# Sharing the evacuation of the broadcast mixer-norm gain between VectorE and ScalarE, and moving the load of its source to the ScalarE DMA queue

A Trainium2 kernel in raw Bass, reviewed for correctness before it was run.

## The reference

~~~python
import jax, jax.numpy as jnp
from jax import lax
import numpy as np
D_MODEL = 1024
BATCH = 1
SEQ = 1024
DEPTH = 1
D_MIX = D_MODEL
D_CONV = D_MIX // 2
N_CONV_HEADS = 8
CONV_WIDTH = 31
D_POOL = D_MIX - D_CONV
POOL_WINDOWS = (2, 4, 8, 16)
N_POOL_GROUPS = len(POOL_WINDOWS)
POOL_GROUP_DIM = D_POOL // N_POOL_GROUPS
D_IN = 2 * D_CONV + D_POOL
D_FF = 2816
FFN_CONV_WIDTH = 3
EPS = 1e-6
kernel_name = "hybrid_conformer_pool_convffn_block"
def _rmsnorm(x, g):
    xf = x.astype(jnp.float32)
    y = xf * lax.rsqrt(jnp.mean(xf * xf, axis=-1, keepdims=True) + EPS)
    return (y * g.astype(jnp.float32)).astype(x.dtype)
def _layernorm(x, g, b):
    xf = x.astype(jnp.float32)
    mu = jnp.mean(xf, axis=-1, keepdims=True)
    xc = xf - mu
    var = jnp.mean(xc * xc, axis=-1, keepdims=True)
    y = xc * lax.rsqrt(var + EPS) * g.astype(jnp.float32) + b.astype(jnp.float32)
    return y.astype(x.dtype)
def _causal_dwconv(x, w, b):
    k, c = w.shape
    y = lax.conv_general_dilated(
        x, w[:, None, :].astype(x.dtype), window_strides=(1,),
        padding=((k - 1, 0),), dimension_numbers=("NWC", "WIO", "NWC"),
        feature_group_count=c)
    return y + b
def _conformer_conv_mixer(a_val, a_gate, conv_w, conv_b, ln_g, ln_b):
    h = a_val * jax.nn.sigmoid(a_gate)
    h = _causal_dwconv(h, conv_w, conv_b)
    h = _layernorm(h, ln_g, ln_b)
    return jax.nn.silu(h)
def _multiscale_pool_mixer(xb, pool_w, pool_scale):
    bsz, s, _ = xb.shape
    xg = xb.reshape(bsz, s, N_POOL_GROUPS, POOL_GROUP_DIM).astype(jnp.float32)
    cs = jnp.cumsum(xg, axis=1)
    pos = jnp.arange(1, s + 1, dtype=jnp.float32)
    outs = []
    for gi, w in enumerate(POOL_WINDOWS):
        c = cs[:, :, gi]
        lag = jnp.pad(c[:, : s - w], ((0, 0), (w, 0), (0, 0)))
        cnt = jnp.minimum(pos, float(w))[None, :, None]
        outs.append((c - lag) / cnt - xg[:, :, gi])
    d = jnp.stack(outs, axis=2).astype(xb.dtype)
    y = jnp.einsum("bsgc,gcd->bsgd", d, pool_w).reshape(bsz, s, D_POOL)
    return y * pool_scale
def setup_inputs(seed: int = 0) -> dict:
    key = jax.random.key(seed)
    ks = jax.random.split(key, 17)
    f32 = jnp.float32
    L = DEPTH
    def nrm(k, shape, scale):
        return jax.random.normal(k, shape, f32) * scale
    return {
        "x": jax.random.normal(ks[0], (BATCH, SEQ, D_MODEL), f32),
        "norm_mix_g": 1.0 + nrm(ks[1], (L, D_MODEL), 0.05),
        "w_in": nrm(ks[2], (L, D_MODEL, D_IN), D_MODEL ** -0.5),
        "conv_a_w": nrm(ks[3], (L, CONV_WIDTH, D_CONV), CONV_WIDTH ** -0.5),
        "conv_a_b": nrm(ks[4], (L, D_CONV), 0.02),
        "ln_a_g": 1.0 + nrm(ks[5], (L, D_CONV), 0.05),
        "ln_a_b": nrm(ks[6], (L, D_CONV), 0.02),
        "pool_w": nrm(ks[7], (L, N_POOL_GROUPS, POOL_GROUP_DIM, POOL_GROUP_DIM), POOL_GROUP_DIM ** -0.5),
        "pool_scale": 1.0 + nrm(ks[8], (L, D_POOL), 0.1),
        "w_out": nrm(ks[9], (L, D_MIX, D_MODEL), D_MIX ** -0.5),
        "norm_ffn_g": 1.0 + nrm(ks[10], (L, D_MODEL), 0.05),
        "w_up": nrm(ks[11], (L, D_MODEL, 2 * D_FF), D_MODEL ** -0.5),
        "conv_f_w": nrm(ks[12], (L, FFN_CONV_WIDTH, D_FF), FFN_CONV_WIDTH ** -0.5),
        "conv_f_b": nrm(ks[13], (L, D_FF), 0.02),
        "w_down": nrm(ks[14], (L, D_FF, D_MODEL), D_FF ** -0.5),
        "norm_final_g": 1.0 + nrm(ks[15], (D_MODEL,), 0.05),
    }
def reference(x, norm_mix_g, w_in, conv_a_w, conv_a_b, ln_a_g, ln_a_b, pool_w,
              pool_scale, w_out, norm_ffn_g, w_up, conv_f_w, conv_f_b, w_down,
              norm_final_g):
    for l in range(DEPTH):
        h = _rmsnorm(x, norm_mix_g[l])
        proj = h @ w_in[l]
        a_val, a_gate, b_in = jnp.split(proj, [D_CONV, 2 * D_CONV], axis=-1)
        ya = _conformer_conv_mixer(a_val, a_gate, conv_a_w[l], conv_a_b[l],
                                   ln_a_g[l], ln_a_b[l])
        yb = _multiscale_pool_mixer(b_in, pool_w[l], pool_scale[l])
        x = x + jnp.concatenate([ya, yb], axis=-1) @ w_out[l]
        h = _rmsnorm(x, norm_ffn_g[l])
        gate, val = jnp.split(h @ w_up[l], 2, axis=-1)
        gate = _causal_dwconv(gate, conv_f_w[l], conv_f_b[l])
        x = x + (jax.nn.silu(gate) * val) @ w_down[l]
    return _rmsnorm(x, norm_final_g)
_drawn_inputs = setup_inputs
def setup_inputs(seed=0):
    import zlib
    import numpy as np
    out = dict(_drawn_inputs(seed))
    spreads = {}
    factors = {'conv_a_b': 3.925, 'ln_a_b': 7.258, 'conv_f_b': 6.64}
    for name, (base, spread) in spreads.items():
        noise = np.random.default_rng([zlib.crc32(name.encode()), seed]).standard_normal(out[name].shape)
        drawn = base * np.exp(spread * noise) if base else spread * noise
        out[name] = __import__('jax').numpy.asarray(drawn.astype(out[name].dtype))
    for name, factor in factors.items():
        out[name] = (out[name] * factor).astype(out[name].dtype)
    return out
~~~

## The kernel before

This version passed the check below.

Parts that the change does not touch are left out, as marked.

~~~python
from contextlib import ExitStack
import concourse.bass as bass
from concourse import mybir
P = 128
BANK = 512
F32 = mybir.dt.float32
F32R = mybir.dt.float32r
ALU = mybir.AluOpType
ACT = mybir.ActivationFunctionType
def hybrid_block(nc, x, norm_mix_g, w_in, conv_a_w, conv_a_b, ln_a_g, ln_a_b, pool_w, pool_scale,
                 w_out, norm_ffn_g, w_up, conv_f_w, conv_f_b, w_down, norm_final_g, out):
    _, SEQ, D = x.shape
    DEPTH, TAPS, D_CONV = conv_a_w.shape
    GROUPS, GDIM = pool_w.shape[1:3]
    D_FF = w_down.shape[1]
    FTAPS = conv_f_w.shape[1]
    WINDOWS = (2, 4, 8, 16)
    EPS = 1e-6
    KT = D // P
    TT = SEQ // P
    HALF = SEQ // 2
    HT = TT // 2
    CT = D_CONV // P
    FT = D_FF // P
    CHUNKS = FT // 2
# ... lines 26 to 39 left out
    CONV_SLOT = 3
    SLOT, J = {}, {}
    SLOTS = {
# ... lines 43 to 51 left out
    PE_ORDER = [
# ... lines 53 to 64 left out
    J_CONST, J_GAIN = J["const",], J["gain",]
    J_T1, J_OUT, J_T2 = ([J[kind, m] for m in range(TT)] for kind in ("t1", "out", "t2"))
    J_IN = [J["in", n] for n in range(2 * CT + GROUPS)]
    J_POOL = [J["pool", n] for n in range(GROUPS)]
    J_LN, J_BACK = ([[J[kind, h, b] for b in range(2)] for h in range(2)] for kind in ("ln", "back"))
    FACTORS = 7
    REST = (T1, T2, T3, T4, B22)
    LAST = CHUNKS - 1
    BLOCKS = [("up", 0, B11), ("up", 1, B11), ("up", 0, B21), ("up", 1, B21)]
# ... lines 74 to 82 left out
    STREAM = [key for i in range(LAST) for key in mixed(i)]
# ... lines 84 to 94 left out
    BLOCK = {key: n for n, key in enumerate(BLOCKS)}
    FIRST_LO = 4
    RING_W = 6
    EARLY = RING_W + 2
# ... lines 99 to 116 left out
    IN_COLS = (0, D_CONV, W2, D_CONV + W2, 2 * D_CONV + W2, 2 * D_CONV)
    OUT_ROWS = (0, 2, 6, 4)
    U_OUT = len(IN_COLS)
    U_FFN = U_OUT + len(OUT_ROWS)
    W_SLOT = (0, 1, 2, 0, 1, 2, 0, 1, 2, 3)
    POOL_UNITS = 3
    def half_count(q, t):
        return 2 * t + q + 1 if q < 2 else 2 * q + t + 1
    with ExitStack() as ctx:
        def sb(name, shape, dt=F32):
            return ctx.enter_context(nc.sbuf_tensor(name, shape, dt))
        def sem(name):
            return ctx.enter_context(nc.semaphore(name))
        ROWS = TAPS + 4
        BIAS, LN_G, LN_B, SCALE = range(TAPS, ROWS)
        HEAD = (TAPS + 1) * CT
        FROWS = (FTAPS + 1) * FT
        REST_ROWS = FROWS + (ROWS - TAPS - 1) * CT
        RING = 8
        def shared(name, shape, dt):
            with nc.sbuf_tensor(name, shape, dt) as view:
                pass
            return view
        act_hi = sb("act_hi", [P, KT, SEQ], F32R)
        act_lo_f = shared("act_lo_f", [P, KT, SEQ], F32)
        act_lo = sb("act_lo", [P, KT, SEQ], F32R)
        with ExitStack() as mixer:
            def early(name, shape, dt=F32):
                return mixer.enter_context(nc.sbuf_tensor(name, shape, dt))
# ... lines 146 to 149 left out
            with nc.sbuf_tensor("pw_hi", [P, GROUPS, P], F32R) as pw_hi:
                with nc.sbuf_tensor("pw_lo", [P, GROUPS, P], F32R) as pw_lo:
                    pass
            gain = early("gain", [P, D])
            prod = early("prod", [P, RING, HALF])
            conv = early("conv", [P, 2, CT, HALF])
# ... lines 156 to 169 left out
        with nc.sbuf_tensor("last_hi", [P, SEQ], F32R) as last_hi:
            with nc.sbuf_tensor("unused", [P, SEQ], F32):
                with nc.sbuf_tensor("junk", [P, 2, SEQ], F32) as junk:
# ... lines 173 to 191 left out
        edge = sb("edge", [P, WINDOWS[-1]])
        gain_part = sb("gain_part", [P, KT])
        eps = sb("eps", [P, 1])
        warm = sb("warm", [P, 1])
        warm_end = sb("warm_end", [P, 1])
        IN, FFN, FINAL, LN = range(4)
# ... lines 198 to 218 left out
        def factor_raw(f, k):
            low, high = slice(0, HALF), slice(HALF, SEQ)
            return {B11: gate_raw(f)[:, low], T1: gate_raw(f)[:, low], T2: gate_raw(f)[:, low],
                    T3: value_raw(f)[:, low], B21: gate_raw(f)[:, high], T4: gate_raw(f)[:, high],
# ... lines 223 to 242 left out
            return s12_f[:, 0, :] if f == 0 else s12_f[:, 1, :] if f % 2 else a11_lo_f[:, :]
        def gv_bufs(f):
            if f % 2 == 0:
                return last_hi[:, :], even[:, :], even_f[:, :]
            return odd_hi[:, :], odd[:, :], odd_f[:, :]
        WHOLE = (FT - 2, FT - 1)
        def part_operand(k):
            low, high = slice(0, HALF), slice(HALF, SEQ)
            return {0: (a11_hi[:, :], a11_lo[:, :]), 1: (s12_hi[:, 1, :], s12[:, 1, :]),
                    2: (s34_hi[:, 0, :], s34[:, 0, :]), 3: (odd_hi[:, high], odd[:, high]),
                    4: (odd_hi[:, low], odd[:, low]), 5: (s12_hi[:, 0, :], s12[:, 0, :]),
                    6: (s34_hi[:, 1, :], s34[:, 1, :])}[k]
        PART_INTO = ((0, 0), (0, 1), (1, 1), (1, 0), (0, 0), (1, 1), (0, 1))
        PART_BEFORE = (4, 6, 5, 3, 0, 2, 1)
        slot = [ctx.enter_context(nc.psum_tensor(f"slot{s}", [P, 2 * BANK], F32)) for s in range(4)]
        def slot_of(n):
            return slot[SLOT[n]]
        consts_loaded = sem("consts_loaded")
        pool_w_loaded = sem("pool_w_loaded")
        gain_part_loaded = sem("gain_part_loaded")
        gain_made = sem("gain_made")
        gain_loaded = sem("gain_loaded")
        half_loaded = [sem(f"half_loaded{n}") for n in range(4)]
        x_loaded = [sem(f"x_loaded{m}") for m in range(TT)]
        raw_loaded = [sem(f"raw_loaded{b}") for b in range(2)]
        stored = [sem(f"stored{b}") for b in range(4)]
        ident_ready = sem("ident_ready")
        small_ready = sem("small_ready")
        pe_done = sem("pe_done")
        chan_ready = sem("chan_ready")
        hi_done = sem("hi_done")
        lo_done = sem("lo_done")
        lo_pool_done = sem("lo_pool_done")
        pw_done = sem("pw_done")
        squares_done = sem("squares_done")
        std_done = sem("std_done")
        rstd_done = sem("rstd_done")
        normed = sem("normed")
        act_hi_done = sem("act_hi_done")
        act_lo_done = sem("act_lo_done")
        gate_half_done = sem("gate_half_done")
        sig_half_done = sem("sig_half_done")
        u_half_done = sem("u_half_done")
# ... lines 286 to 363 left out
        POOL_TILES = (2, TT - 3)
        def out_count(m):
            return sum(k not in POOL_TILES for k in range(m + 1))
        HI_PIECES = [
# ... lines 368 to 372 left out
        LO_PIECES = [
# ... lines 374 to 378 left out
        HI_DONE = {piece: n + 1 for n, piece in enumerate(HI_PIECES)}
        LO_DONE = {piece: n + 1 for n, piece in enumerate(LO_PIECES)}
        JOINED = {(0, 0): 1, (0, 1): 1, (1, 0): 2, (1, 1): 2, (2, 0): 3, (2, 1): 3, (3, 0): 4, (3, 1): 4}
        LIGHT = {(0, 0): 5, (0, 1): 20, (1, 0): 11, (2, 0): 11, (1, 1): 12, (3, 0): 10, (2, 1): 14, (3, 1): 14}
        FIRST_TAPS = [(0, 0), (0, 1), (1, 0), (1, 1), (2, 0), (2, 1), (3, 0), (3, 1)]
        PRODUCTS = [
# ... lines 385 to 395 left out
        ADDS = [
# ... lines 397 to 412 left out
        WINDOW_STEPS = [sum(2 * (k + 1) for k in range(g, GROUPS)) for g in range(GROUPS)]
        read = {J_CONST: (chan_ready, 2), J_GAIN: (gain_made, 1)}
        def t1_low(m, parts=(0, 1)):
            return max(LO_DONE["t1", m, r] for r in parts) if m < HT else LO_DONE["t1", m]
# ... lines 417 to 425 left out
                read[J_BACK[h][b]] = (act_lo_done, max(LO_DONE["ya", h, 2 * b + c] for c in range(2)))
        for m in range(TT):
            read[J_OUT[m]] = (x1_done, m + 1)
            read[J_T2[m]] = (act_lo_done, LO_DONE["t2", m]) if m < HT else (a22_ready, m - HT + 1)
        def half_of(buf, columns, t):
            if columns:
                return buf.rearrange("p (k n) -> p k n", k=KT)[:, :, t * P:(t + 1) * P]
            return buf[:, t * D:(t + 1) * D]
        def whole(buf, columns):
            return buf.rearrange("p (k n) -> p k n", k=KT if columns else 2)
        U2, U3, V1, G1, V0 = range(5)
        def sum_count(f, n):
            early = {(1, U2): 5, (1, U3): 6, (0, V0): 7}
            return early[f, n] if (f, n) in early else 5 * f + n + 1
        def lo_count(n):
            return n - FIRST_LO + 1
        def tile_of(m):
            q = m - HT
            return q, slice(m * P, (m + 1) * P), slice(q * P, (q + 1) * P)
        def psum_half(n, b):
            return slot_of(n)[:, b * BANK:(b + 1) * BANK].rearrange("p (k n) -> p k n", k=HT)
        block = ctx.enter_context(nc.Block())
        @block.sync
        def _(sp):
            def load_x(m):
                sp.dma_start(x_sb[:, m, :], x_rows[:, m, :]).then_inc(x_loaded[m], 16)
            def load_gain(src):
                sp.dma_start(gain[:, :], src.broadcast_to([P, D])).then_inc(gain_loaded, 16)
            def load_unit(q):
                if q >= 2 + POOL_UNITS:
                    sp.wait_ge(lo_done, 2 * (q - 2 - POOL_UNITS) + 2)
                elif q >= 2:
                    sp.wait_ge(lo_pool_done, half_count(q - 2, 1))
                if q < U_OUT:
                    src = w_in_v[:, :, IN_COLS[q]:IN_COLS[q] + W2]
                else:
                    src = w_out_v[:, OUT_ROWS[q - U_OUT]:OUT_ROWS[q - U_OUT] + 2, :]
                sp.dma_start(whole(raw[:, q % 2, :], q < U_OUT), src).then_inc(raw_loaded[q % 2], 16)
            def load_half(q, t):
                at = IN_COLS[q] + t * P
                sp.dma_start(half_of(raw[:, q, :], True, t), w_in_v[:, :, at:at + P]).then_inc(half_loaded[2 * q + t], 16)
            def load_gate(f):
                if f > 1:
                    sp.wait_ge(block_lo, lo_count(BLOCK["up", 0 if f == 2 else f - 1, T4]))
                src = w_up_v[:, :, f * P:(f + 1) * P]
                sp.dma_start(gate_raw(f).rearrange("p (k n) -> p k n", k=KT), src)\
                  .then_inc(gate1_loaded if f == 1 else gate_loaded, 16)
            def load_value(f, a):
                if f > 1:
                    sp.wait_ge(block_lo, lo_count(BLOCK["up", 0 if f == 2 else f - 1, B22 if a else T3]))
                src = w_up_v[:, a * HT:(a + 1) * HT, D_FF + f * P:D_FF + (f + 1) * P]
                sp.dma_start(value_raw(f)[:, a * HALF:(a + 1) * HALF].rearrange("p (k n) -> p k n", k=HT), src)\
                  .then_inc((value1_loaded if f == 1 else value_loaded)[a], 16)
            def load_up(f):
                load_value(f, 0)
                load_gate(f)
                load_value(f, 1)
            def load_down(i, kk):
                if i == 0:
                    last_read = ("up", 1, B22 if kk else T4)
                else:
                    last_read = ("part", i - 1, 6 if kk else 5)
                sp.wait_ge(block_lo, lo_count(BLOCK[last_read]))
                sp.dma_start(raw[:, 1, kk * SEQ:(kk + 1) * SEQ], w_down_v[:, 2 * i + kk, :])\
                  .then_inc(down_loaded[kk], 16)
            sp.dma_start(gain_part[:, :], norm_mix_g.rearrange("a (p c) -> (a p) c", p=P)).then_inc(gain_part_loaded, 16)
            for m in range(HT):
                load_x(m)
            load_half(0, 0)
            load_half(1, 0)
            load_x(HT)
            load_x(HT + 1)
            load_half(0, 1)
            load_x(HT + 2)
            load_x(HT + 3)
            load_half(1, 1)
            def load_rows(dst, at, src):
                rows = src.rearrange("r (c p) -> (r c) p", p=P)
                n = rows.shape[0]
                sp.dma_start(dst[at:at + n, :], rows).then_inc(consts_loaded, 16)
                return at + n
            load_rows(head_rows, load_rows(head_rows, 0, conv_a_w[0]), conv_a_b)
            at = load_rows(rest_rows, load_rows(rest_rows, 0, conv_f_w[0]), conv_f_b)
            for v in (ln_a_g, ln_a_b, pool_scale):
                at = load_rows(rest_rows, at, v)
            sp.dma_start(pw_raw, pool_w_v).then_inc(pool_w_loaded, 16)
            for q in range(2, U_FFN):
                load_unit(q)
            sp.wait_ge(pe_done, J_POOL[-1] + 1)
            load_gain(norm_ffn_g)
            sp.wait_ge(lo_done, 2 * (U_FFN - POOL_UNITS) - 2)
            load_up(0)
            sp.wait_ge(lo_done, 2 * (U_FFN - POOL_UNITS))
            load_gate(1)
            load_value(1, 0)
            load_value(1, 1)
            for j in range(CT):
                for h in range(2):
                    sp.wait_ge(conv_done[h], JOINED[j, h])
                load_x(HT + j)
            load_up(2)
# ... lines 527 to 535 left out
            load_down(LAST, 1)
            sp.wait_ge(pe_done, J["up", FT - 1, B22] + 1)
            sp.dma_start(final_gain[:, :], norm_final_g.rearrange("(a d) -> a d", a=1).broadcast_to([P, D]))\
              .then_inc(final_gain_loaded, 16)
            for m in range(TT - 1):
                if m in POOL_TILES:
                    sp.wait_ge(pool_out_ready, POOL_TILES.index(m) + 1)
                else:
                    sp.wait_ge(out_ready, out_count(m))
                sp.dma_start(out_rows[:, m, :], raw[:, m % 4 // 2, (m % 2) * D:(m % 2 + 1) * D])\
                  .then_inc(stored[m % 4], 16)
            for c in range(2):
                sp.wait_ge(out_ready, out_count(TT - 2) + 1 + c)
                sp.dma_start(out_rows[:, TT - 1, c * BANK:(c + 1) * BANK],
                             raw[:, 1, D + c * BANK:D + (c + 1) * BANK]).then_inc(stored[3], 16)
            for b in range(4):
                sp.wait_ge(stored[b], 16 * (3 if b == 3 else 2))
        @block.gpsimd
        def _(pool):
# ... lines 555 to 606 left out
            def s4_begin(m):
                q, cols, pair = tile_of(m)
                pool.wait_ge(s2_sum, q + 1)
                nc.gpsimd.tensor_tensor(sums_f[:, q, S4, 1], act_hi[:, HT:KT, pair].bitcast(F32),
                                        sums_f[:, q, S2, 1], ALU.subtract).then_inc(s4_part, 1)
            def s4_complete(m):
                q, cols, pair = tile_of(m)
                pool.wait_ge(s4_part, q + 1)
                nc.gpsimd.tensor_tensor(sums_f[:, q, S4, 1], sums_f[:, q, S4, 1],
                                        act_lo[:, HT:KT, pair].bitcast(F32), ALU.add).then_inc(s4_sum, 1)
            def low(*key):
                n = BLOCK[key]
# ... lines 619 to 807 left out
        def _(act):
            def norm_std(row, m):
# ... lines 810 to 819 left out
                nc.scalar.activation(std[:, row, m:m + 1], sumsq[:, row, m:m + 1], ACT.Sqrt,
                                     bias=eps[:, 0:1], scale=1.0 / D).then_inc(std_done, 1)
            def transposed_hi(n, m, rows=slice(0, KT)):
                act.wait_ge(pe_done, n + 1)
                nc.scalar.activation(act_hi[:, rows, m * P:(m + 1) * P],
                                     slot_of(n)[:, :].rearrange("p (k n) -> p k n", k=KT)[:, rows, :],
                                     ACT.Copy).then_inc(act_hi_done, 1)
            def half_hi(q, t):
                s, columns = W_SLOT[q], q < U_OUT
                last_user = {(3, 0): J_IN[0], (3, 1): J_IN[2], (4, 0): J_IN[1], (4, 1): J_IN[3], (5, 0): J_IN[4], (5, 1): J_IN[6]}
                for b in range(2):
                    last_user |= {(6, b): J_IN[7], (7, b): J_IN[9], (8, b): J_IN[2 * CT + 3]}
                if q < 2:
                    act.wait_ge(half_loaded[2 * q + t], 16)
                else:
                    act.wait_ge(raw_loaded[q % 2], 16 * (q // 2))
                if (q, t) in last_user:
                    act.wait_ge(pe_done, last_user[q, t] + 1)
                elif q == U_FFN - 1:
                    act.wait_ge(act_lo_done, LO_DONE["diff", GROUPS - 1])
                nc.scalar.activation(half_of(w_hi[s][:, :], columns, t),
                                     half_of(raw[:, q % 2, :], columns, t), ACT.Copy).then_inc(hi_done, 1)
            act.wait_ge(small_ready, 1)
            nc.scalar.activation(warm[:, :], eps[:, :], ACT.Sqrt)
            def t1_hi(m):
                transposed_hi(J_T1[m], m)
            def t1_half_hi(m, r):
                transposed_hi(J_T1[m], m, slice(r * HT, (r + 1) * HT))
            def consts_out(b):
                consts = slot_of(J_CONST)
                if b == 0:
                    act.wait_ge(pe_done, J_CONST + 1)
                    nc.scalar.activation(chan_head[:, :], consts[:, 0:HEAD], ACT.Copy).then_inc(chan_ready, 1)
                else:
                    nc.scalar.activation(chan_rest[:, :], consts[:, BANK:BANK + REST_ROWS],
                                         ACT.Copy).then_inc(chan_ready, 1)
            def first_sigmoid():
                act.wait_ge(gate_half_done, 2)
                act.wait_ge(pe_done, J_T1[6] + 1)
                nc.scalar.activation(tmp[:, 0, 0:HALF], slot_of(J_IN[1])[:, 0:HALF], ACT.Sigmoid)\
                  .then_inc(sig_half_done, 1)
            def pool_w_hi():
                act.wait_ge(pool_w_loaded, 16)
                act.wait_ge(normed, TT)
                nc.scalar.activation(pw_hi[:, :, :], pw_raw, ACT.Copy).then_inc(pw_done, 1)
            def gate_sigmoid(j):
                n = J_IN[2 * j + 1]
# ... lines 867 to 869 left out
                a = HALF if j == 0 else 0
                nc.scalar.activation(tmp[:, j % 2, a:SEQ], slot_of(n)[:, a:SEQ], ACT.Sigmoid).then_inc(sig_done, 1)
            def pool_tokens(g):
                n = J_IN[2 * CT + GROUPS - 1 - g]
                act.wait_ge(pe_done, n + 1)
                a = HALF if g == 1 else 0
                nc.scalar.activation(tokens[:, g, a:SEQ], slot_of(n)[:, a:SEQ], ACT.Copy).then_inc(tokens_ready, 1)
            def pool_tokens_half():
                n = J_IN[2 * CT + 2]
                act.wait_ge(tokens_half_made, 1)
                nc.scalar.activation(tokens[:, 1, 0:HALF], slot_of(n)[:, 0:HALF], ACT.Copy)\
                  .then_inc(tokens_half_read, 1)
            def first_tap(j, h):
# ... lines 883 to 894 left out
            def product(j, h, s):
# ... lines 896 to 906 left out
                nc.scalar.activation(prod[:, (n - 1) % RING, a - h * HALF:HALF], u[:, j, a - s:(h + 1) * HALF - s],
                                     ACT.Copy, scale=chan_col(j, TAPS - 1 - s)).then_inc(product_done, 1)
            def products(j, h, first, end):
                for s in range(first, end):
# ... lines 911 to 916 left out
            def ln_z(h, i):
                a = h * HT
                act.wait_ge(ln_shift_done, 2 * h + i // 2 + 1)
                bank = slice((i % 2) * BANK, (i % 2 + 1) * BANK)
                nc.scalar.activation(conv[:, h, i, :], slot_of(J_LN[h][i // 2])[:, bank], ACT.Identity,
                                     bias=shift[:, a + i:a + i + 1],
                                     scale=rstd[:, LN, a + i:a + i + 1]).then_inc(z_done, 1)
            def ln_silu(h, j):
                n = J_BACK[h][j // 2]
                y = slot_of(n)[:, (j % 2) * BANK:(j % 2 + 1) * BANK]
                act.wait_ge(pe_done, n + 1)
                nc.scalar.activation(y, y, ACT.Silu, scale=chan_col(j, LN_G),
                                     bias=chan_col(j, LN_B)).then_inc(silu_done, 1)
                act.wait_ge(silu_done, h * CT + j + 1)
                nc.scalar.activation(act_hi[:, j, h * HALF:(h + 1) * HALF], y,
                                     ACT.Copy).then_inc(act_hi_done, 1)
            def diff_hi(n):
                g = GROUPS - 1 - n
                act.wait_ge(pe_done, J_IN[-1] + 1)
                act.wait_ge(d_step, 3 * (n + 1))
                nc.scalar.activation(act_hi[:, CT + g, :], tokens[:, g, :], ACT.Copy).then_inc(act_hi_done, 1)
            def pool_output(n):
                g = GROUPS - 1 - n
                act.wait_ge(pe_done, J_POOL[n] + 1)
                nc.scalar.activation(act_hi[:, CT + g, :], slot_of(J_POOL[n])[:, :], ACT.Copy,
                                     scale=chan_col(g, SCALE)).then_inc(act_hi_done, 1)
            def block_high(*key):
# ... lines 944 to 969 left out
                else:
                    act.wait_ge(pe_done, block_used(block_before(n)))
                nc.scalar.activation(block_at(n, 0), block_raw(n), ACT.Copy).then_inc(block_hi, 1)
            def a22_high(m):
                q, cols, pair = tile_of(m)
                act.wait_ge(pe_done, J_T2[m] + 1)
                nc.scalar.activation(act_lo_f[:, HT:KT, cols], psum_half(J_T2[m], 1), ACT.Copy)\
                  .then_inc(a22_copied, 1)
                nc.scalar.activation(act_hi[:, HT:KT, cols], psum_half(J_T2[m], 1), ACT.Copy)\
                  .then_inc(a22_hi_done, 1)
            def s1_high(m):
                q, cols, pair = tile_of(m)
                act.wait_ge(s1_sum, q + 1)
                nc.scalar.activation(act_hi[:, 0:HT, cols], act_lo_f[:, 0:HT, cols], ACT.Copy).then_inc(s1_hi_done, 1)
            def s2_high(m):
                q, cols, pair = tile_of(m)
                act.wait_ge(s2_sum, q + 1)
                nc.scalar.activation(sums[:, q, S2, 0], sums_f[:, q, S2, 1], ACT.Copy).then_inc(s2_hi_done, 1)
            def s3_high(m):
                q, cols, pair = tile_of(m)
                act.wait_ge(s3_sum, q + 1)
                nc.scalar.activation(sums[:, q, S3, 0], sums_f[:, q, S3, 1], ACT.Copy).then_inc(s3_hi_done, 1)
            def s4_high(m):
                q, cols, pair = tile_of(m)
                act.wait_ge(s4_sum, q + 1)
                nc.scalar.activation(sums[:, q, S4, 0], sums_f[:, q, S4, 1], ACT.Copy).then_inc(s4_hi_done, 1)
            def t2_std(m):
                act.wait_ge(x1_done, m + 1)
# ... lines 998 to 1000 left out
            def p1_copy(f):
                act.wait_ge(pe_done, J["up", f, B11] + 1)
                if f >= 2:
                    g = 0 if f == 2 else f - 1
                    act.wait_ge(sum_step, sum_count(g, V0))
                nc.scalar.activation(u2_buf(f), slot[gate_slot(f)][:, 0:BANK], ACT.Copy).then_inc(p1_copied, 1)
            def last_tap(f):
                act.wait_ge(pe_done, J["up", f, B21] + 1)
# ... lines 1009 to 1019 left out
            def gv_high(f):
                act.wait_ge(gated, f + 1)
                if f == FT - 2:
                    act.wait_ge(pe_done, J["up", FT - 1, B22] + 1)
                nc.scalar.activation(gv_bufs(f)[0], gv_bufs(f)[2], ACT.Copy).then_inc(gv_hi_done, 1)
            def a11_high(i):
                act.wait_ge(gated, 2 * i + 1)
                if i:
                    act.wait_ge(pe_done, J["part", i - 1, 0, 1] + 1)
                nc.scalar.activation(a11_hi[:, :], even_f[:, 0:HALF], ACT.Copy).then_inc(a11_hi_done, 1)
            def d3_high(i):
                act.wait_ge(d3_sum, i + 1)
                nc.scalar.activation(s34_hi[:, 0, :], s34_f[:, 0, :], ACT.Copy).then_inc(d3_hi_done, 1)
            def odd_high(i):
                act.wait_ge(gated, 2 * i + 2)
                nc.scalar.activation(odd_hi[:, :], odd_f[:, :], ACT.Copy).then_inc(odd_hi_done, 1)
            def d12_high(i):
                act.wait_ge(d2_sum, i + 1)
                if i == 0:
                    act.wait_ge(pe_done, J["up", 2, B11] + 1)
                nc.scalar.activation(s12_hi[:, :, :], s12_f[:, :, :], ACT.Copy).then_inc(d12_hi_done, 1)
            def d4_high(i):
                act.wait_ge(d4_sum, i + 1)
                nc.scalar.activation(s34_hi[:, 1, :], s34_f[:, 1, :], ACT.Copy).then_inc(d4_hi_done, 1)
            def high(f, k):
                block_high("up", f, k)
            def down_high(i, b):
                block_high("down", i, b)
            def t2_hi(m):
                transposed_hi(J_T2[m], m)
            norm_std(IN, 0)
            norm_std(IN, 1)
            norm_std(IN, 2)
            norm_std(IN, 3)
            t1_half_hi(0, 1)
            half_hi(0, 0)
            t1_half_hi(0, 0)
            t1_half_hi(1, 1)
            t1_half_hi(1, 0)
            t1_half_hi(2, 0)
            half_hi(1, 0)
            t1_half_hi(3, 0)
            norm_std(IN, 4)
            t1_half_hi(2, 1)
            t1_half_hi(3, 1)
            norm_std(IN, 5)
            half_hi(0, 1)
            t1_hi(4)
            norm_std(IN, 6)
            half_hi(1, 1)
            t1_hi(5)
            norm_std(IN, 7)
# ... lines 1072 to 1318 left out
            for m in range(TT - 1):
                act.wait_ge(x2_done, m + 1)
                norm_std(FINAL, m)
                if m in POOL_TILES:
                    act.wait_ge(rstd_done, 2 * TT + m + 1)
                    nc.scalar.activation(x_sb[:, m, :], slot[down_slot(m)][:, :], ACT.Copy,
                                         scale=rstd[:, FINAL, m:m + 1]).then_inc(scaled, 1)
            def half_squares(c, total):
                act.wait_ge(x2_done, TT + c)
                act.wait_ge(squares_done, 3 * TT - 1 + c)
                cols = slice(c * BANK, (c + 1) * BANK)
                nc.scalar.activation(junk[:, 1, cols], slot[down_slot(TT - 1)][:, cols], ACT.Square, accum_out=total).then_inc(squares_done, 1)
            first_sum, first_mean = sumsq[:, IN, 0:1], std[:, IN, 0:1]
# ... lines 1332 to 1334 left out
              .then_inc(half_sum_done, 1)
            half_squares(1, sumsq[:, FINAL, TT - 1:TT])
            act.wait_ge(squares_done, 3 * TT + 1)
            act.wait_ge(half_sum_done, 1)
            nc.scalar.activation(std[:, FINAL, TT - 1:TT], sumsq[:, FINAL, TT - 1:TT], ACT.Sqrt,
                                 bias=first_mean, scale=1.0 / D).then_inc(std_done, 1)
        @block.vector
        def _(dve):
            def norm_apply(row, m):
                n = row * TT + m + 1
                if row == IN and m >= 2:
                    dve.wait_ge(pe_done, J_T1[m - 2] + 1)
                dve.wait_ge(std_done, n)
                nc.vector.reciprocal(rstd[:, row, m:m + 1], std[:, row, m:m + 1]).then_inc(rstd_done, 1)
                dve.wait_ge(rstd_done, n)
                if row == FINAL:
                    dve.wait_ge(final_gain_loaded, 16)
                elif row == FFN:
                    dve.wait_ge(gain_loaded, 16)
                else:
                    dve.wait_ge(gain_made, 1)
                if row == FINAL:
                    if m >= 4:
                        dve.wait_ge(stored[m % 4], 16)
                    dst, done = raw[:, m % 4 // 2, (m % 2) * D:(m % 2 + 1) * D], out_ready
                else:
                    dst, done = tmp[:, m % 2, :], normed
                g = final_gain if row == FINAL else gain
                src = slot[down_slot(m)][:, :] if row == FINAL else x_sb[:, m, :]
                nc.vector.scalar_tensor_tensor(dst, src, rstd[:, row, m:m + 1], g[:, :],
                                               ALU.mult, ALU.mult).then_inc(done, 1)
            def gain_out():
                dve.wait_ge(pe_done, J_GAIN + 1)
                nc.vector.tensor_copy(gain[:, :].rearrange("p (q c) -> p c q", c=KT),
                                      slot_of(J_GAIN)[:, :].rearrange("p (c q) -> p c q", c=KT)).then_inc(gain_made, 1)
            def transposed_lo(n, m, count, rows=slice(0, KT)):
                dve.wait_ge(act_hi_done, count)
                cols = slice(m * P, (m + 1) * P)
                nc.vector.tensor_tensor(act_lo[:, rows, cols],
                                        slot_of(n)[:, :].rearrange("p (k n) -> p k n", k=KT)[:, rows, :],
                                        act_hi[:, rows, cols].bitcast(F32), ALU.subtract).then_inc(act_lo_done, 1)
            def unit_lo(q, t):
                s, columns = W_SLOT[q], q < U_OUT
                dve.wait_ge(hi_done, 2 * q + t + 1)
                nc.vector.tensor_tensor(half_of(w_lo[s][:, :], columns, t),
                                        half_of(raw[:, q % 2, :], columns, t),
                                        half_of(w_hi[s][:, :].bitcast(F32), columns, t),
                                        ALU.subtract).then_inc(lo_done, 1)
            def t1_lo(m):
                transposed_lo(J_T1[m], m, HI_DONE["t1", m])
            def t1_half_lo(m, r):
                transposed_lo(J_T1[m], m, HI_DONE["t1", m, r], slice(r * HT, (r + 1) * HT))
            taps_made = {}
            conv_count = [0]
            last_step = {}
            def tap(j, h):
# ... lines 1391 to 1426 left out
            def make_u(j, half=None):
# ... lines 1428 to 1430 left out
                a, e = (0, SEQ) if half is None else (half * HALF, (half + 1) * HALF)
                nc.vector.tensor_tensor(u[:, j, a:e], slot_of(J_IN[2 * j])[:, a:e], tmp[:, j % 2, a:e],
                                        ALU.mult).then_inc(u_half_done if half == 0 else u_done, 1)
            def pool_difference(g):
# ... lines 1435 to 1448 left out
            def ln_stat(h, i):
                n = J_LN[h][i // 2]
                dve.wait_ge(pe_done, n + 1)
                nc.vector.bn_stats(bn[:, h * HT + i, :], slot_of(n)[:, (i % 2) * BANK:(i % 2 + 1) * BANK])\
                  .then_inc(ln_stat_done, 1)
            def ln_aggr(h, b):
# ... lines 1455 to 1465 left out
            def ya_lo(h, j):
                cols = slice(h * HALF, (h + 1) * HALF)
                dve.wait_ge(act_hi_done, HI_DONE["ya", h, j])
                nc.vector.tensor_tensor(act_lo[:, j, cols],
                                        slot_of(J_BACK[h][j // 2])[:, (j % 2) * BANK:(j % 2 + 1) * BANK],
                                        act_hi[:, j, cols].bitcast(F32), ALU.subtract)\
                  .then_inc(act_lo_done, 1)
            def x1(m):
                dve.wait_ge(pe_done, J_OUT[m] + 1)
                if m >= HT:
                    dve.wait_ge(x_loaded[m], 32)
                nc.vector.tensor_tensor(x_sb[:, m, :], x_sb[:, m, :], slot_of(J_OUT[m])[:, :],
                                        ALU.add).then_inc(x1_done, 1)
            def t2_lo(m):
# ... lines 1480 to 1485 left out
            def yb_lo(n):
                g = GROUPS - 1 - n
                dve.wait_ge(act_hi_done, HI_DONE["yb", n])
                nc.vector.scalar_tensor_tensor(act_lo[:, CT + g, :], slot_of(J_POOL[n])[:, :],
                                               chan_col(g, SCALE), act_hi[:, CT + g, :].bitcast(F32),
                                               ALU.mult, ALU.subtract).then_inc(act_lo_done, 1)
# ... lines 1492 to 1496 left out
            def s1_make(m):
                q, cols, pair = tile_of(m)
                dve.wait_ge(a22_copied, q + 1)
                nc.vector.tensor_tensor(act_lo_f[:, 0:HT, cols], psum_half(J_T2[m], 0), act_lo_f[:, HT:KT, cols],
                                        ALU.add).then_inc(s1_sum, 1)
            def s2_make(m):
# ... lines 1503 to 1507 left out
            def a22_low(m):
# ... lines 1509 to 1511 left out
                nc.vector.tensor_tensor(act_lo[:, HT:KT, cols], psum_half(J_T2[m], 1),
                                        act_hi[:, HT:KT, cols].bitcast(F32), ALU.subtract).then_inc(a22_ready, 1)
            def s1_low(m):
                q, cols, pair = tile_of(m)
# ... lines 1516 to 1948 left out
        def _(pe):
# ... lines 1950 to 1969 left out
            def gain_rows():
                pe.wait_ge(gain_part_loaded, 16)
                pe.wait_ge(ident_ready, 2)
                slot_read(J_GAIN)
# ... lines 1974 to 1984 left out
            def t1(m):
                pe.wait_ge(ident_ready, 2)
                transpose_tile(J_T1[m], m, m + 1)
            def column_part(ps, s, t, h, rows=range(KT)):
                w = [whole(b[s][:, :], True)[:, :, t * P:(t + 1) * P] for b in (w_hi, w_lo)]
                for k in rows:
# ... lines 1991 to 2047 left out
            LAST_TILE = (7, 7)
# ... lines 2049 to 2330 left out
_INS = ["x", "norm_mix_g", "w_in", "conv_a_w", "conv_a_b", "ln_a_g", "ln_a_b", "pool_w", "pool_scale",
        "w_out", "norm_ffn_g", "w_up", "conv_f_w", "conv_f_b", "w_down", "norm_final_g"]
def kernel(**inputs):
# ... lines 2334 to 2339 left out
    for name in _INS:
        a = np.ascontiguousarray(inputs[name])
        arrays[f"in_{name}"] = a
        args.append(nc.dram_tensor(f"in_{name}", a.shape, mybir.dt.from_np(a.dtype), kind="ExternalInput").ap())
    out = nc.dram_tensor("out_0", inputs["x"].shape, F32, kind="ExternalOutput").ap()
# ... lines 2345 to 2348 left out
~~~

## The change

The change shortens the start of the kernel, where every normalised tile waits for the mixer gain to be spread over all partitions. The small `gain_part` load moves from the sync queue to ScalarE's queue, so the first `x` tile no longer queues behind it. The copy of the broadcast gain out of PSUM is divided: VectorE takes the first `KT - 2` column groups and the otherwise idle ScalarE takes the last two. A new semaphore, `gain_rest_made`, tells `norm_apply` that the second part is in place.

~~~diff
--- before.py
+++ after.py
@@ -260,8 +260,9 @@
         consts_loaded = sem("consts_loaded")
         pool_w_loaded = sem("pool_w_loaded")
         gain_part_loaded = sem("gain_part_loaded")
         gain_made = sem("gain_made")
+        gain_rest_made = sem("gain_rest_made")
         gain_loaded = sem("gain_loaded")
         half_loaded = [sem(f"half_loaded{n}") for n in range(4)]
         x_loaded = [sem(f"x_loaded{m}") for m in range(TT)]
         raw_loaded = [sem(f"raw_loaded{b}") for b in range(2)]
@@ -443,8 +444,12 @@
             q = m - HT
             return q, slice(m * P, (m + 1) * P), slice(q * P, (q + 1) * P)
         def psum_half(n, b):
             return slot_of(n)[:, b * BANK:(b + 1) * BANK].rearrange("p (k n) -> p k n", k=HT)
+        def gain_columns(columns):
+            return gain[:, :].rearrange("p (q c) -> p c q", c=KT)[:, columns, :]
+        def gain_spread(columns):
+            return slot_of(J_GAIN)[:, :].rearrange("p (c q) -> p c q", c=KT)[:, columns, :]
         block = ctx.enter_context(nc.Block())
         @block.sync
         def _(sp):
             def load_x(m):
@@ -487,9 +492,8 @@
                     last_read = ("part", i - 1, 6 if kk else 5)
                 sp.wait_ge(block_lo, lo_count(BLOCK[last_read]))
                 sp.dma_start(raw[:, 1, kk * SEQ:(kk + 1) * SEQ], w_down_v[:, 2 * i + kk, :])\
                   .then_inc(down_loaded[kk], 16)
-            sp.dma_start(gain_part[:, :], norm_mix_g.rearrange("a (p c) -> (a p) c", p=P)).then_inc(gain_part_loaded, 16)
             for m in range(HT):
                 load_x(m)
             load_half(0, 0)
             load_half(1, 0)
@@ -838,10 +842,15 @@
                 elif q == U_FFN - 1:
                     act.wait_ge(act_lo_done, LO_DONE["diff", GROUPS - 1])
                 nc.scalar.activation(half_of(w_hi[s][:, :], columns, t),
                                      half_of(raw[:, q % 2, :], columns, t), ACT.Copy).then_inc(hi_done, 1)
+            act.dma_start(gain_part[:, :], norm_mix_g.rearrange("a (p c) -> (a p) c", p=P)).then_inc(gain_part_loaded, 16)
             act.wait_ge(small_ready, 1)
             nc.scalar.activation(warm[:, :], eps[:, :], ACT.Sqrt)
+            def gain_rest():
+                act.wait_ge(pe_done, J_GAIN + 1)
+                columns = slice(KT - 2, KT)
+                nc.scalar.activation(gain_columns(columns), gain_spread(columns), ACT.Copy).then_inc(gain_rest_made, 1)
             def t1_hi(m):
                 transposed_hi(J_T1[m], m)
             def t1_half_hi(m, r):
                 transposed_hi(J_T1[m], m, slice(r * HT, (r + 1) * HT))
@@ -1046,8 +1055,9 @@
             def down_high(i, b):
                 block_high("down", i, b)
             def t2_hi(m):
                 transposed_hi(J_T2[m], m)
+            gain_rest()
             norm_std(IN, 0)
             norm_std(IN, 1)
             norm_std(IN, 2)
             norm_std(IN, 3)
@@ -1352,8 +1362,9 @@
                 elif row == FFN:
                     dve.wait_ge(gain_loaded, 16)
                 else:
                     dve.wait_ge(gain_made, 1)
+                    dve.wait_ge(gain_rest_made, 1)
                 if row == FINAL:
                     if m >= 4:
                         dve.wait_ge(stored[m % 4], 16)
                     dst, done = raw[:, m % 4 // 2, (m % 2) * D:(m % 2 + 1) * D], out_ready
@@ -1364,10 +1375,10 @@
                 nc.vector.scalar_tensor_tensor(dst, src, rstd[:, row, m:m + 1], g[:, :],
                                                ALU.mult, ALU.mult).then_inc(done, 1)
             def gain_out():
                 dve.wait_ge(pe_done, J_GAIN + 1)
-                nc.vector.tensor_copy(gain[:, :].rearrange("p (q c) -> p c q", c=KT),
-                                      slot_of(J_GAIN)[:, :].rearrange("p (c q) -> p c q", c=KT)).then_inc(gain_made, 1)
+                columns = slice(0, KT - 2)
+                nc.vector.tensor_copy(gain_columns(columns), gain_spread(columns)).then_inc(gain_made, 1)
             def transposed_lo(n, m, count, rows=slice(0, KT)):
                 dve.wait_ge(act_hi_done, count)
                 cols = slice(m * P, (m + 1) * P)
                 nc.vector.tensor_tensor(act_lo[:, rows, cols],
~~~

## The check

The check is the build for the chip, then a run in the instruction-level simulator with its race detector on. The run must end, and the outputs must be finite and agree with the reference within bounds. The ways it can end:

A. it passes
B. a data race: two accesses to the same memory (SBUF, PSUM or DRAM) that nothing orders, a PSUM bank conflict among them
C. a semaphore race: a wait that different increments can meet, or an increment or clear that is not ordered with a wait and can change what the wait sees
D. deadlock or hang: instructions wait on each other for ever, whether the build finds the cycle, the simulator stops, or the run times out
E. NaN or inf turns up in an output or on the way
F. wrong values: finite, but they differ from the reference by more than the check allows
G. a read of memory that was never written or still holds another tile's data, or an access out of bounds
H. the build refuses the kernel: no space, an operand or instruction that the hardware rules do not allow, or a check of the builder such as low-precision accumulation
I. the chip stops the program with an error

## The review, before the run

**Shapes and layout.** `KT` is 8. `gain_spread` views the 1024-word slot as `p (c q)`, 128 words per group. `gain_columns` views `gain` as `p (q c)` and transposes it. Both give `[128, 6, 128]` for VectorE and `[128, 2, 128]` for ScalarE. Together they write every element of `gain` once. Both sides are fp32, so values do not change.

**The moved DMA.** `act.dma_start(gain_part[:, :], ...)` is the only increment of `gain_part_loaded`, by 16. `gain_rows` waits for 16. Nothing wrote `gain_part` before, and the ACT queue can issue plain loads. Safe.

**Deadlock.** `gain_rest()` stands before `norm_std(IN, 0)` and waits for `pe_done >= J_GAIN + 1`. The visible part of `gain_rows` needs `gain_part_loaded`, now issued ahead of any ScalarE wait, and `ident_ready`. In the earlier version the first transposes already needed `normed`, hence `gain_made`, hence this PE job. The job therefore cannot depend on the later `t1_half_hi` or `consts_out`. No cycle appears.

**Readers of `gain`.** `norm_apply` for row `IN` waits on `gain_made` and `gain_rest_made`, one increment each. The later `load_gain(norm_ffn_g)` sits behind `J_POOL[-1]`, which follows those reads.

**Reuse of the PSUM slot.** The `read` map still says `J_GAIN: (gain_made, 1)` and omits ScalarE's read. The first `t1` waits for `normed`, which follows `gain_rest_made`, and PE is in order. Any job from that transpose on is covered transitively. Only a job between the gain and the first `t1`, in the same slot, would be exposed. The order table is not shown, but this looks unlikely.

**The PSUM reads themselves.** This place deserves the least trust. A slot is `[P, 2 * BANK]` with `BANK = 512`, so bank 0 holds words 0–511 and bank 1 holds words 512–1023.
- VectorE's `slice(0, KT - 2)` reads words 0–767: all of bank 0 and words 512–767 of bank 1.
- ScalarE's `slice(KT - 2, KT)` reads words 768–1023, entirely in bank 1.

Both engines read bank 1 on all 128 partitions, hence in all four quadrants. Both are released by the same condition, `wait_ge(pe_done, J_GAIN + 1)`. VectorE does not wait for `gain_rest_made` before `tensor_copy`, and ScalarE does not wait for `gain_made` before its activation. Both semaphores are first waited on in `norm_apply`, after the copies. Nothing orders the two reads.

The Trainium skill's PSUM page says two engines may not access one bank and quadrant together. It includes a ScalarE read against a VectorE read at disjoint columns, and reports a collision error and wrong data. Disjoint words are therefore no defence.

Timing might keep the cycles apart, since VectorE goes through 512 words of bank 0 first while ScalarE needs only 256 words. That is luck and not an ordering; a late ScalarE would meet VectorE in bank 1.

The visible code elsewhere cuts at banks: `t1_half_hi` takes four of eight groups, `psum_half` takes one bank, and `half_squares` takes `c * BANK`. A cut at `KT // 2` would have followed that pattern.

**The SBUF writes.** The two engines write interleaved words of `gain` (six of every eight, and two of every eight), also unordered. They are disjoint by element, so exact tracking accepts them. Tracking by address range would report them as well.

**Remaining doubt.** The detector might ignore read against read in a bank, and then the run should pass.

Chances: A 0.20, B 0.73, C 0.01, D 0.02, E 0.00, F 0.01, G 0.01, H 0.01, I 0.01.

Forecast: B

## The result

The version failed with a data race.

~~~text
PsumBankConflict: PSUM bank conflict (core 0): Activation READ(slot2) and the earlier DVE READ(slot2) both use PSUM bank 5, partitions 0-31, and nothing orders them: the earlier instruction is DVE instruction #1 and engine Activation is only synchronized with DVE instructions through #0. Two engines may not access one 2048-byte PSUM bank within the same 32-partition quadrant at the same time, reads included and whether or not their bytes overlap (here partitions 0-127 on DVE and 0-127 on Activation): the bank is one single-ported RAM per partition and the hardware does not arbitrate. On trn2 the NEFF runs to completion and NRT reports TRAINIUM_NC_ERROR_TYPE_PSUM_COLLISION (NRT_EXEC_COMPLETED_WITH_ERR, code 1004), a colliding read can return corrupted data and a colliding Activation or DVE write is mostly dropped; measured for every pairing of a PE write, an Activation read or write and a DVE read or write in one block, clean across quadrants and across banks. Order the two with a semaphore wait, or put them on different banks. (neuron-cc's scheduler fences such pairs, in a pass concourse does not run; Tile serializes the accesses to each PSUM bank.)
Prior Instruction I-3050 : DVE TensorCopy wait:S[pe_done]>=1 out=[dt.float32@gain_set:[[1024, 128], [1, 6], [8, 128]]] in=[dt.float32@slot2_set:[[1024, 128], [1, 768]]]  update:S[gain_made]++1
Current Instruction I-1482 : ACT Activation wait:S[pe_done]>=1 out=[dt.float32@gain_set+6:[[1024, 128], [1, 2], [8, 128]]] in=[dt.float32@slot2_set+768:[[1024, 128], [1, 256]], 0, 1, 0] func=ActivationFunctionType.Copy  update:S[gain_rest_made]++1
~~~

## The repair

A later version passed the same check. Against the failing version:

~~~diff
--- before.py
+++ after.py
@@ -842,19 +842,19 @@
                 elif q == U_FFN - 1:
                     act.wait_ge(act_lo_done, LO_DONE["diff", GROUPS - 1])
                 nc.scalar.activation(half_of(w_hi[s][:, :], columns, t),
                                      half_of(raw[:, q % 2, :], columns, t), ACT.Copy).then_inc(hi_done, 1)
             act.dma_start(gain_part[:, :], norm_mix_g.rearrange("a (p c) -> (a p) c", p=P)).then_inc(gain_part_loaded, 16)
             act.wait_ge(small_ready, 1)
             nc.scalar.activation(warm[:, :], eps[:, :], ACT.Sqrt)
             def gain_rest():
                 act.wait_ge(pe_done, J_GAIN + 1)
-                columns = slice(KT - 2, KT)
+                columns = slice(HT, KT)
                 nc.scalar.activation(gain_columns(columns), gain_spread(columns), ACT.Copy).then_inc(gain_rest_made, 1)
             def t1_hi(m):
                 transposed_hi(J_T1[m], m)
             def t1_half_hi(m, r):
                 transposed_hi(J_T1[m], m, slice(r * HT, (r + 1) * HT))
             def consts_out(b):
                 consts = slot_of(J_CONST)
                 if b == 0:
                     act.wait_ge(pe_done, J_CONST + 1)
@@ -1370,19 +1370,19 @@
                     dst, done = raw[:, m % 4 // 2, (m % 2) * D:(m % 2 + 1) * D], out_ready
                 else:
                     dst, done = tmp[:, m % 2, :], normed
                 g = final_gain if row == FINAL else gain
                 src = slot[down_slot(m)][:, :] if row == FINAL else x_sb[:, m, :]
                 nc.vector.scalar_tensor_tensor(dst, src, rstd[:, row, m:m + 1], g[:, :],
                                                ALU.mult, ALU.mult).then_inc(done, 1)
             def gain_out():
                 dve.wait_ge(pe_done, J_GAIN + 1)
-                columns = slice(0, KT - 2)
+                columns = slice(0, HT)
                 nc.vector.tensor_copy(gain_columns(columns), gain_spread(columns)).then_inc(gain_made, 1)
             def transposed_lo(n, m, count, rows=slice(0, KT)):
                 dve.wait_ge(act_hi_done, count)
                 cols = slice(m * P, (m + 1) * P)
                 nc.vector.tensor_tensor(act_lo[:, rows, cols],
                                         slot_of(n)[:, :].rearrange("p (k n) -> p k n", k=KT)[:, rows, :],
                                         act_hi[:, rows, cols].bitcast(F32), ALU.subtract).then_inc(act_lo_done, 1)
             def unit_lo(q, t):
                 s, columns = W_SLOT[q], q < U_OUT
~~~

## Which parts matter

Each of these was run through the same check:

- only the part of the repair at lines 851 to 851 (from `columns = slice(KT - 2, KT)`) of the failing version: failed with a data race, as before
- only the part of the repair at lines 1379 to 1379 (from `columns = slice(0, KT - 2)`) of the failing version: read memory that it had not written, or went out of bounds ("RuntimeError: Attempt to read data for sbuf tensor gain (id: 15) accessed memory that's partially uninitialized")

## Why

The fault is that two engines read one PSUM bank with nothing between them to order the reads.

The gain is spread in a slot of `2 * BANK` words, and `gain_spread` cuts those 1024 words into 8 groups of 128. The bank boundary is at word 512, which is the boundary between groups 3 and 4. The change cuts at group 6 instead:

- `columns = slice(0, KT - 2)` in `gain_out` gives VectorE groups 0 to 5, which are words 0–767. The message shows the same run, `[1, 768]` from `slot2_set`.
- `columns = slice(KT - 2, KT)` in `gain_rest` gives ScalarE groups 6 and 7, which are words 768–1023. The message shows `slot2_set+768` with `[1, 256]`.

Words 512–767 and words 768–1023 lie in the same upper bank of the slot. The message calls it bank 5, which fits slot 2 holding banks 4 and 5. Both instructions cover partitions 0–127, so they share every quadrant. The tool names the first, partitions 0–31.

Nothing orders the two. Both instructions carry `wait:S[pe_done]>=1`, so both are released by the same PE job. `gain_made` and `gain_rest_made` are incremented by the copies and waited on together only later, in `norm_apply`. The message agrees: the earlier read is DVE instruction #1, and Activation is synchronised with DVE only through #0. Whether #0 is an instruction in the code left out or means none at all, the printed text does not say.

The earlier version was clean here because `gain_out` alone read both banks of the slot.

The repair moves both cuts to `HT`. `HT` is `TT // 2`, which is 4 at this size. VectorE then reads words 0–511, all in the lower bank, and ScalarE reads words 512–1023, all in the upper one. The two copies may still run side by side, but they no longer read a common bank. This cures the fault rather than quieting the check, because the shared bank is gone.

The runs of parts separate the two lines:

- With only ScalarE's line changed, VectorE still reads words 512–767 of the bank that ScalarE reads. Both copies then also write groups 4 and 5 of `gain`, with nothing to order the writes. That run failed with a data race, as before; which pair of accesses it named is not printed.
- With only VectorE's line changed, VectorE stays in the lower bank and ScalarE in the upper, so the race is no longer what stops the run. But groups 4 and 5 are then copied by nobody. In each run of eight words of `gain`, words 4 and 5 stay unwritten. That run failed with a read of `gain` as "partially uninitialized".

So VectorE's line removes the conflict, and ScalarE's line gives the dropped groups an owner. Both are needed to pass.

The moved `gain_part` load, the new semaphore and its wait, and the `read` entry `J_GAIN: (gain_made, 1)` stay as they were in the version that passed, so none of them caused this failure. The unordered, interleaved writes of `gain` also remain, now four words of every eight from each engine. The check accepts them.

The repair relies on `HT` being half of `KT`. That holds here because `SEQ` and `D` are both 1024. `KT // 2` would state the bank cut directly (not run).

The evidence does not settle how many cycles, if any, the two reads would share on a chip.

## On a chip

It can do harm: the PSUM page of the Trainium skill reports that a ScalarE read overlapping a VectorE read on one bank and quadrant raises a collision error (status 1004), even at disjoint columns, and that colliding reads mostly return wrong data, which here could corrupt the mixer gain applied to every `x` tile. Whether the two reads overlap in this kernel depends on when ScalarE starts relative to VectorE's first 512 words, and no chip run is shown.

## The review in hindsight

The forecast was right, and the cause named is the one the tool reported. The deciding step turned group slices into word ranges and set them against `BANK`: "VectorE's `slice(0, KT - 2)` reads words 0–767: all of bank 0 and words 512–767 of bank 1", with ScalarE "entirely in bank 1". It then checked that `wait_ge(pe_done, J_GAIN + 1)` releases both copies and that neither waits for the other, and it did not take disjoint words as a defence. The cut it suggested, `KT // 2`, equals the repair's `HT` at this size.

The doubt that the detector "might ignore read against read" is answered by the message, which says "reads included". The worry about interleaved writes of `gain` is answered by the repaired version, which keeps them and passes.

One step is an inference and not something read in the code: for "The first `t1` waits for `normed`", the visible `t1` shows only a wait on `ident_ready` and a call to `transpose_tile`, whose body is not printed. The inference is reasonable, because `norm_apply` writes `tmp` and, from the third tile on, first waits for the `t1` job of two tiles before. The forecast did not rest on it.

## What to carry to other kernels

When the evacuation of a PSUM tile is split between two engines, convert each slice into word ranges and put the cut on a 512-word fp32 bank boundary, or order the two copies with a semaphore. Reads of disjoint words in one bank and quadrant by two engines still conflict when nothing orders them. When a cut moves, change both sides together and check that the pieces still cover the whole destination, because moving only one side here led either to a data race again or to unwritten words.
